# A change to a kernel

A Trainium2 kernel in raw Bass for eight cores. Each change is traced through the code before it is run; then its result is given, and at the end why.

## The inputs

From the reference program:

~~~python
D_MODEL = 1024
BATCH = 8
SEQ = 4096
DEPTH = 1
HEAD_DIM = 64
N_HEADS_DIL = 8
N_HEADS_SB = 8
D_DIL = N_HEADS_DIL * HEAD_DIM
D_SB = N_HEADS_SB * HEAD_DIM
D_MIX = D_DIL + D_SB
D_IN = 3 * D_DIL + 3 * D_SB
D_FF = -(-(8 * D_MODEL) // (3 * 256)) * 256
DILATED_PAIRS = ((128, 1), (512, 4), (2048, 16))
BLOCK = 128
ROPE_THETA = 10000.0
EPS = 1e-6
def setup_inputs(seed: int = 0) -> dict:
    key = jax.random.key(seed)
    ks = jax.random.split(key, 12)
    f32 = jnp.float32
    def gain(k, n):
        return (1.0 + 0.02 * jax.random.normal(k, (DEPTH, n))).astype(f32)
    return {
        "x": jax.random.normal(ks[0], (BATCH, SEQ, D_MODEL), f32),
        "attn_norm_w": gain(ks[1], D_MODEL),
        "w_in": jax.random.normal(ks[2], (DEPTH, D_MODEL, D_IN), f32) * D_MODEL ** -0.5,
        "q_norm_w": gain(ks[3], HEAD_DIM),
        "k_norm_w": gain(ks[4], HEAD_DIM),
        "dil_out_norm_w": gain(ks[5], D_DIL),
        "sb_out_norm_w": gain(ks[6], D_SB),
        "w_out": jax.random.normal(ks[7], (DEPTH, D_MIX, D_MODEL), f32) * D_MIX ** -0.5,
        "ffn_norm_w": gain(ks[8], D_MODEL),
        "w_gate": jax.random.normal(ks[9], (DEPTH, D_MODEL, D_FF), f32) * D_MODEL ** -0.5,
        "w_up": jax.random.normal(ks[10], (DEPTH, D_MODEL, D_FF), f32) * D_MODEL ** -0.5,
        "w_down": jax.random.normal(ks[11], (DEPTH, D_FF, D_MODEL), f32) * D_FF ** -0.5,
    }
~~~

## The kernel

This version passes the check below. Parts that the changes do not touch are left out, as marked.

~~~python
from contextlib import ExitStack
import numpy as np
import concourse.bass as bass
import concourse.mybir as mybir
from concourse.bass_utils import run_bass_kernel_spmd
F32 = mybir.dt.float32
BF16 = mybir.dt.bfloat16
AF = mybir.ActivationFunctionType
ALU = mybir.AluOpType
AX = mybir.AxisListType
S = 4096
D = 1024
NB = S // 128
DFF = 2816
NFC = DFF // 128
EPS = 1e-6
NSTEP = 72
EMAX = 2.0 ** 31
def dil_steps():
    return ([(1, 0, n) for n in range(0, 32, 2)] + [(4, c, n) for c in range(4) for n in range(0, 8, 2)] +
            [(16, c, 0) for c in range(16)])
ND = 48
# ... lines 23 to 41 left out
def proj_first(t):
    a, b = [], []
    if 2 <= t < 10:
        for u in (2 * (t - 2), 2 * (t - 2) + 1):
            a += [("M", u), ("R", u)]
    if t >= 3 and t % 2 and t < 10:
        a.append(("T", (t - 3) // 2))
    if 1 <= t < 9:
        b += [("P", 2 * (t - 1)), ("P", 2 * (t - 1) + 1), ("V", t - 1)]
    return a, b
def sb_steps():
    return [(pi, G, J) for pi in range(4) for G in range(8) for J in range(2 * G + 1, -1, -1)]
def build():
    nc = bass.Bass("TRN2", target_bir_lowering=False)
    def din(name, shape):
        return nc.dram_tensor(name, list(shape), F32, kind="ExternalInput").ap()
    x_d = din("x", [S, D])
    anw_d = din("anw_bc", [128, D])
    fnw_d = din("fnw_bc", [128, D])
# ... lines 61 to 67 left out
    out_d = nc.dram_tensor("out", [S, D], F32, kind="ExternalOutput").ap()
    oA_d = nc.dram_tensor("oA_d", [4, 128, S], BF16).ap()
    es = ExitStack()
    def sb(name, shape, dt, stack=None):
        return (stack or es).enter_context(nc.sbuf_tensor(name, list(shape), dt))
    def sem(name):
        return es.enter_context(nc.semaphore(name))
    pz = es.enter_context(nc.psum_tensor("pz", [128, 2, 2, 512], F32))
    pc = es.enter_context(nc.psum_tensor("pc", [128, 2, 512], F32))
    po = es.enter_context(nc.psum_tensor("po", [128, 2, 512], F32))
    banks = [pz[:, 0, 0, :], pz[:, 0, 1, :], pz[:, 1, 0, :], pz[:, 1, 1, :],
             pc[:, 0, :], pc[:, 1, :], po[:, 0, :], po[:, 1, :]]
    bT = [b.bitcast(BF16) for b in banks]
    ident = sb("ident", [128, 128], BF16)
# ... lines 82 to 85 left out
    wcol = sb("wcol_sb", [128, 8], F32)
# ... lines 87 to 99 left out
    oB = sb("oB", [128, 4, S], BF16)
    e_x = ExitStack()
    qkvX = sb("qkvX", [128, 3, S], BF16, e_x)
    V2X = sb("V2X", [128, NB, 128], BF16, e_x)
    e_x.close()
    oA = sb("oA", [128, 4, S], BF16)
    e_att = ExitStack()
    hT = sb("hT", [128, 8, S], BF16, e_att)
    Wp = sb("Wp", [128, 8, 384], BF16, e_att)
# ... lines 109 to 133 left out
    e_f = ExitStack()
    Wd = sb("Wd", [128, NFC, D], BF16, e_f)
    Wo = sb("Wo", [128, 8, D], BF16, e_f)
    x1 = sb("x1", [128, 4, D], F32, e_f)
    h2T = sb("h2T", [128, 8, 512], BF16, e_f)
    actT = sb("actT", [128, NFC, 512], BF16, e_f)
    ring = [sb(f"ring{i}", [128, 8, 256], BF16, e_f) for i in range(3)]
    fnw = sb("fnw", [128, D], F32, e_f)
    sg = [sb(f"sg{i}", [128, 512], BF16, e_f) for i in range(2)]
    h2 = [sb(f"h2{i}", [128, D], BF16, e_f) for i in range(2)]
    junk2 = sb("junk2", [128, D], BF16, e_f)
    ss2 = sb("ss2", [128, 12], F32, e_f)
    so = [sb(f"so{g}", [128, 512], BF16, e_f) for g in range(2)]
    sot = [sb(f"sot{g}", [128, 512], BF16, e_f) for g in range(2)]
    ro = sb("ro", [128, 24], F32, e_f)
    e_f.close()
    qkv_of = [qkvX, qkvT, qkvX, qkvT]
    V2_of = [V2X, V2, V2X, V2]
    bar = sem("bar")
    w_small = sem("w_small")
# ... lines 154 to 162 left out
    p_V = sem("p_V"); d_vt = sem("d_vt"); p_T = sem("p_T"); d_vr = sem("d_vr")
    p_s = sem("p_s"); a_ex = sem("a_ex"); d_mk = sem("d_mk"); p_pv = sem("p_pv")
    a_cp = sem("a_cp"); d_ad = sem("d_ad"); a_nl = sem("a_nl"); a_ne = sem("a_ne"); d_nm = sem("d_nm")
    oA_out = [sem(f"oA_out{i}") for i in range(2)]; oA_in = sem("oA_in")
    p_pf = sem("p_pf"); a_pf = sem("a_pf"); d_pf = sem("d_pf")
    d_so = sem("d_so"); g_so = sem("g_so"); p_ms = sem("p_ms"); a_ro = sem("a_ro"); d_ro = sem("d_ro"); d_wo = sem("d_wo")
    p_v2 = sem("p_v2"); d_v2 = sem("d_v2"); p_un = sem("p_un"); a_un = sem("a_un"); d_un = sem("d_un")
    p_z = sem("p_z"); a_E = sem("a_E"); d_M = sem("d_M"); d_c = sem("d_c"); d_F = sem("d_F"); d_B = sem("d_B"); d_G = sem("d_G"); a_sp = sem("a_sp"); p_C = sem("p_C")
    a_X = sem("a_X"); d_A = sem("d_A"); p_o = sem("p_o"); d_oB = sem("d_oB")
    w_o = [sem(f"w_o{c}") for c in range(8)]; w_d = [sem("w_d0"), sem("w_d1")]
    x1_in = [sem(f"x1_in{i}") for i in range(4)]
    p_y = sem("p_y"); d_y = sem("d_y"); a_s2 = sem("a_s2"); a_sd2 = sem("a_sd2"); d_r2 = sem("d_r2")
    d_h2 = sem("d_h2"); p_t2 = sem("p_t2"); a_h2 = sem("a_h2")
    w_g = [sem(f"w_g{i}") for i in range(3)]
    p_g = sem("p_g"); p_u = sem("p_u"); a_sg = sem("a_sg"); d_act = sem("d_act")
    p_dn = sem("p_dn"); d_dn = sem("d_dn")
    o_out = [sem(f"o_out{i}") for i in range(4)]
    steps = sb_steps()
    NS = len(steps)
# ... lines 182 to 193 left out
    NU = len(units) // 3
# ... lines 195 to 207 left out
    def pbank(kind, n):
        return po[:, turn_of[(kind, n)] % 2, :]
    def ts(t):
        return slice(t * 512, (t + 1) * 512)
    def blk(t):
        return slice(t * 128, (t + 1) * 128)
    def kb2(J, b):
        return slice(J * 256 + b, J * 256 + b + 255, 2)
    def toks(r, c, n, nblk):
        lo = n * 128 * r + c
        return slice(lo, lo + (128 * nblk - 1) * r + 1, r)
    def qk_ready(g):
        p, k = g // ND, g % ND
        return 16 * p + (2 * (k // 2) + 2 if k < 16 else 16)
    def pe_program(e):
        e.wait_ge(g_mat, 4)
        def turn_free(kind, n):
            k = turn_of[(kind, n)]
            if k >= 2:
                kind2, n2 = turn[k - 2]
                e.wait_ge(left_by[kind2], n2 + 1)
        def project(use):
# ... lines 230 to 253 left out
            else:
                p, ri, g8 = n // 12, n % 12 // 4, n % 4
                r = (1, 4, 16)[ri]
                nb = NB // r
                e.wait_ge(d_vt, 8 * p + (2 * g8 + 2 if ri == 0 else 8))
                for j in range(8):
                    bl = g8 * 8 + j
# ... lines 261 to 330 left out
        nbar = 1
# ... lines 332 to 348 left out
        def last_call_done(qq):
            e.wait_ge(a_pf, 4 * qq)
            e.wait_ge(d_pf, 4 * qq)
# ... lines 352 to 390 left out
        def o(t):
# ... lines 392 to 395 left out
            if first and t:
                e.wait_ge(d_oB, run_of[t])
            for b in range(2):
                for h in range(2):
                    hs = slice(h * 64, (h + 1) * 64)
                    ins = e.matmul(po[hs, 0, q0:512], lhsT=V2_of[pi][:, 2 * J + b, hs], rhs=E2[t % 5][:, b, h, q0:512],
                                   start=first and b == 0, stop=(J == 0 and b == 1), skip_group_check=True)
            ins.then_inc(p_o, 1)
        def unit(n, half):
            pi, kind, t, by, k = units[n]
            if half == 0:
# ... lines 407 to 425 left out
        for t in range(NS + 4):
# ... lines 427 to 434 left out
            if 0 <= t - 1 < NS:
                cum(t - 1)
        e.wait_ge(a_E, NS)
        nbar += 1
        e.drain().then_inc(bar, 1)
        e.wait_ge(bar, 5 * nbar)
        ny = 0
        for t in range(8):
            if t == 0:
                e.wait_ge(d_so, 14)
            else:
                e.wait_ge(g_so, 14 * t)
            for b4 in range(4):
                for g in range(2):
                    ins = e.matmul(banks[2][:, b4 * 2 + g:b4 * 2 + g + 1], lhsT=so[g][:, blk(b4)],
                                   rhs=ones[:, 0:1], start=True, stop=True)
            ins.then_inc(p_ms, 1)
            for b4 in range(4):
                tb = t * 4 + b4
                for half in range(2):
                    for g in range(2):
                        if ny >= 2:
                            e.wait_ge(d_y, ny - 1)
                        if ny == 0:
                            e.wait_ge(d_wo, 4)
                        if ny == 1:
                            e.wait_ge(d_wo, 8)
                        for c in range(4):
                            ins = e.matmul(banks[ny % 2], lhsT=(oA, oB)[g][:, c, blk(tb)], rhs=Wo[:, g * 4 + c, ts(half)],
                                           start=(c == 0), stop=(c == 3))
                        ins.then_inc(p_y, 1)
                        ny += 1
            for b4 in range(4):
                tb = t * 4 + b4
                e.wait_ge(d_h2, tb + 1)
                if b4 == 0:
                    e.wait_ge(a_ro, t + 1)
                if tb >= 2:
                    e.wait_ge(a_h2, tb - 1)
                for c in range(8):
                    ins = e.transpose(bT[2 + tb % 2][:, blk(c)], h2[tb % 2][:, blk(c)], ident[:])
                ins.then_inc(p_t2, 1)
            e.wait_ge(a_h2, 4 * (t + 1))
            for fc in range(NFC):
                n = t * NFC + fc
                rg = n % 3
# ... lines 481 to 489 left out
                for c in range(8):
                    ins = e.matmul(banks[bg + 1], lhsT=ring[rg][:, c, 128:256], rhs=h2T[:, c, :], start=(c == 0), stop=(c == 7))
                ins.then_inc(p_u, 1)
            e.wait_ge(d_act, (t + 1) * NFC)
            if t == 0:
                e.wait_ge(w_d[0], 16)
                e.wait_ge(w_d[1], 16)
            for b4 in range(4):
                for half in range(2):
                    e.wait_ge(d_y, ny - 1)
                    for fc in range(NFC):
                        ins = e.matmul(banks[ny % 2], lhsT=actT[:, fc, blk(b4)], rhs=Wd[:, fc, ts(half)],
                                       start=(fc == 0), stop=(fc == NFC - 1))
                    ins.then_inc(p_y, 1)
                    ny += 1
    def act_program(e):
        def square(U):
            e.wait_ge(p_P, U + 1)
            e.wait_ge(d_qkw, 1)
            if U >= 3:
                e.wait_ge(p_R, U - 2)
                e.wait_ge(g_t1, U - 2)
            e.activation(out=qw[U % 3][:], in_=pbank("P", U), func=AF.Identity, scale=qkw[:, U % 2:U % 2 + 1]).then_inc(a_qw, 1)
            if U >= 2:
                e.wait_ge(p_M, U - 1)
            e.activation(out=sq[U % 2][:], in_=pbank("P", U), func=AF.Square).then_inc(a_sq, 1)
        def root(U):
            e.wait_ge(p_M, U + 1)
            if U >= 2:
                e.wait_ge(d_qk, U - 1)
            e.activation(out=rs[U % 2][:], in_=pbank("M", U), func=AF.Ln, scale=1.0 / 64, bias=EPS).then_inc(a_ln, 1)
            e.wait_ge(a_ln, U + 1)
            e.activation(out=rs[U % 2][:], in_=rs[U % 2][:], func=AF.Exp, scale=-0.5).then_inc(a_rs, 1)
        def mean_square(t):
            for b in range(4):
                tb = t * 4 + b
                e.wait_ge(x_in[tb % 8], 16 * (tb // 8 + 1))
                if tb:
                    e.wait_ge(a_ss, tb)
                e.activation(out=junk[:], in_=xs[tb % 8][:], func=AF.Square, accum_out=ssA[:, tb:tb + 1]).then_inc(a_ss, 1)
            c4 = slice(t * 4, t * 4 + 4)
            e.wait_ge(a_ss, 4 * (t + 1))
            e.activation(out=rsA[:, c4], in_=ssA[:, c4], func=AF.Ln, scale=1.0 / D, bias=EPS).then_inc(a_lnA, 1)
            e.wait_ge(a_lnA, t + 1)
            e.activation(out=rsA[:, c4], in_=rsA[:, c4], func=AF.Exp, scale=-0.5).then_inc(a_rsA, 1)
        mean_square(0)
        for t in range(11):
# ... lines 537 to 544 left out
        for g in range(4 * ND + 11):
            p, k = g // ND, g % ND
            if g < 4 * ND:
# ... lines 548 to 550 left out
                if g >= 4:
                    e.wait_ge(p_pv, g - 3)
                e.activation(out=expS[g % 4][:, :, q0:512], in_=pz[:, g % 2, :, q0:512], func=AF.Exp).then_inc(a_ex, 1)
            if p and 3 <= k < 11:
                m = 8 * (p - 1) + k - 3
# ... lines 556 to 575 left out
        nbar = 1
        e.drain().then_inc(bar, 1)
        e.wait_ge(bar, 5 * nbar)
        def proj_fm(q, dst, scale):
            for t in range(0, 8, 2):
                e.wait_ge(p_pf, 8 * q + t + 1)
                e.activation(out=qkvX[:, dst, ts(t)], in_=banks[0], func=AF.Copy, scale=scale).then_inc(a_pf, 1)
        proj_fm(0, 0, 0.125)
        proj_fm(1, 1, 1.0)
        proj_fm(2, 2, 1.0)
        def E(t):
            pi, G, J = steps[t]
            q0 = 256 if J == 2 * G + 1 else 0
            e.wait_ge(p_z, t + 1)
            if t >= 5:
                e.wait_ge(p_o, t - 4)
            e.activation(out=E2[t % 5][:, :, :, q0:512], in_=pz[:, :, :, q0:512], func=AF.Exp).then_inc(a_E, 1)
        def L(t):
            pi, G, J = steps[t]
            q0 = 256 if J == 2 * G + 1 else 0
            e.wait_ge(d_G, t + 1)
            e.activation(out=L2[t % 3][:, :, q0:512], in_=L2[t % 3][:, :, q0:512], func=AF.Ln, bias=1.0,
                         scale=1.0).then_inc(a_sp, 1)
        def X(t):
            pi, G, J = steps[t]
            q0 = 256 if J == 2 * G + 1 else 0
            e.wait_ge(p_C, t + 1)
            if t >= 2:
                e.wait_ge(d_A, 2 * (t - 1))
            e.activation(out=X2[t % 2][:, :, q0:512], in_=pc[:, :, q0:512], func=AF.Exp, scale=-1.0).then_inc(a_X, 1)
        def unit(n):
            pi, kind, t, by, k = units[n]
            if by == 0:
                e.wait_ge(p_un, n + 1)
                e.activation(out=qkv_of[pi][:, "qkv".index(kind), ts(t)], in_=po[:, 1, :], func=AF.Copy,
                             scale=0.125 if kind == "q" else 1.0).then_inc(a_un, 1)
        for t in range(NS + 2):
            if t < NS:
# ... lines 614 to 620 left out
        nbar += 1
        e.drain().then_inc(bar, 1)
        e.wait_ge(bar, 5 * nbar)
        for t in range(8):
            e.wait_ge(p_ms, t + 1)
            if t:
                e.wait_ge(d_ro, t)
            e.activation(out=ro[:, 0:8], in_=banks[2][:, 0:8], func=AF.Sqrt, scale=1.0 / 512, bias=EPS).then_inc(a_ro, 1)
            for b4 in range(4):
                tb = t * 4 + b4
                e.wait_ge(d_y, t * 24 + 4 * (b4 + 1))
                if tb:
                    e.wait_ge(a_s2, tb)
                if t:
                    e.wait_ge(d_r2, t)
                e.activation(out=junk2[:], in_=x1[:, b4, :], func=AF.Square, accum_out=ss2[:, b4:b4 + 1]).then_inc(a_s2, 1)
            e.wait_ge(a_s2, 4 * (t + 1))
            if t:
                e.wait_ge(d_r2, t)
            e.activation(out=ss2[:, 4:8], in_=ss2[:, 0:4], func=AF.Sqrt, scale=1.0 / D, bias=EPS).then_inc(a_sd2, 1)
            for b4 in range(4):
                tb = t * 4 + b4
                e.wait_ge(p_t2, tb + 1)
                if t and b4 == 0:
                    e.wait_ge(p_u, t * NFC)
                e.activation(out=h2T[:, :, blk(b4)], in_=bT[2 + tb % 2].rearrange("p (c t) -> p c t", t=128),
                             func=AF.Copy).then_inc(a_h2, 1)
            for fc in range(NFC):
                n = t * NFC + fc
                e.wait_ge(p_g, n + 1)
                if n >= 2:
                    e.wait_ge(d_act, n - 1)
                e.activation(out=sg[n % 2][:], in_=banks[4 + (n % 2) * 2], func=AF.Silu).then_inc(a_sg, 1)
    def dve_program(e):
        e.wait_ge(w_small, 48)
        e.tensor_scalar(out=qkw[:, 0:1], in0=qkw[:, 0:1], scalar1=0.125, scalar2=None, op0=ALU.mult).then_inc(d_qkw, 1)
        def sine(U):
            e.wait_ge(p_R, U + 1)
            e.wait_ge(cs_in[U // 2 % 2], 16 * (U // 4 + 1))
            e.tensor_tensor(out=t2[U % 2][:], in0=pbank("R", U), in1=cs[U // 2 % 2][:, 1, :], op=ALU.mult).then_inc(d_t2, 1)
        def rotate(U):
            p, t = U // 16, U % 16 // 2
            e.wait_ge(g_t1, U + 1)
            e.wait_ge(d_t2, U + 1)
            e.tensor_tensor(out=t1[U % 2][:], in0=t1[U % 2][:], in1=t2[U % 2][:], op=ALU.add).then_inc(d_t1, 1)
            e.wait_ge(a_rs, U + 1)
            e.wait_ge(d_t1, U + 1)
            if p >= 2 and U % 16 == 0:
                e.wait_ge(p_s, ND * (p - 1))
            e.tensor_tensor(out=qk[p % 2][:, U % 2, ts(t)], in0=t1[U % 2][:], in1=rs[U % 2][:], op=ALU.mult).then_inc(d_qk, 1)
        def v_tile(n):
            e.wait_ge(p_V, n + 1)
            if n >= 8 and n % 8 == 0:
                e.wait_ge(p_T, 12 * (n // 8))
            e.tensor_copy(out=vT[:, ts(n % 8)], in_=pbank("V", n)).then_inc(d_vt, 1)
        def v_rows(n):
            A, g8 = n // 4, n % 4
            e.wait_ge(p_T, n + 1)
            if A >= 2 and g8 == 0:
                e.wait_ge(p_pv, 16 * (A - 1))
            e.tensor_copy(out=Vr[A % 2][:, g8 * 8:(g8 + 1) * 8, :],
                          in_=pbank("T", n).bitcast(BF16).rearrange("p (j d) -> p j d", d=128)).then_inc(d_vr, 1)
        for t in range(11):
# ... lines 684 to 690 left out
            if t < 8:
                e.wait_ge(a_rsA, t + 1)
                for b in range(4):
# ... lines 694 to 696 left out
                    e.scalar_tensor_tensor(out=hn[b][:], in0=xs[tb % 8][:], scalar=rsA[:, tb:tb + 1],
                                           in1=anw[:], op0=ALU.mult, op1=ALU.mult).then_inc(d_hn, 1)
            for kind, n in behind:
                if kind == "V":
                    v_tile(n)
            if t < 8:
                for b in range(4):
                    tb = t * 4 + b
                    e.wait_ge(p_tA, tb + 1)
                    e.tensor_copy(out=hT[:, :, blk(tb)], in_=bT[b].rearrange("p (c t) -> p c t", t=128)).then_inc(d_hT, 1)
        for g in range(4 * ND + 11):
            p, k = g // ND, g % ND
# ... lines 709 to 745 left out
        nbar = 1
        e.drain().then_inc(bar, 1)
        e.wait_ge(bar, 5 * nbar)
        def proj_fm(q, dst, scale):
            for t in range(1, 8, 2):
                e.wait_ge(p_pf, 8 * q + t + 1)
                e.tensor_scalar(out=qkvX[:, dst, ts(t)], in0=banks[1], scalar1=scale, scalar2=None,
                                op0=ALU.mult).then_inc(d_pf, 1)
# ... lines 754 to 760 left out
        def store_o(t):
            pi, G, J = steps[t]
            if J == 0:
                e.wait_ge(p_o, t + 1)
                e.tensor_copy(out=oB[:, pi, ts(G)], in_=po[:, 0, :]).then_inc(d_oB, 1)
        def A(t, b):
            if not 0 <= t < NS:
                return
            pi, G, J = steps[t]
            q0 = 256 if J == 2 * G + 1 else 0
            E = E2[t % 5][:, b, :, q0:512]
            e.wait_ge(a_X, t + 1)
            e.tensor_tensor(out=E, in0=E, in1=X2[t % 2][:, :, q0:512], op=ALU.mult).then_inc(d_A, 1)
        def EG(t):
            pi, G, J = steps[t]
            q0 = 256 if J == 2 * G + 1 else 0
            E = E2[t % 5]
# ... lines 778 to 781 left out
            if J >= 2 * G:
                e.wait_ge(d_c, 2 * t + 2)
                ev = E[:, :, :, q0:q0 + 256]
                e.tensor_tensor(out=ev, in0=ev, in1=sbm[:].rearrange("p (b q) -> p b q", b=2).unsqueeze(2)
                                .to_broadcast([128, 2, 2, 256]), op=ALU.mult).then_inc(d_M, 1)
                e.wait_ge(d_M, diag_upto[t + 1])
            else:
# ... lines 789 to 791 left out
            e.tensor_scalar(out=F2[:, :, q0:512], in0=E[:, 0, :, q0:512], scalar1=1.0, scalar2=None,
                            op0=ALU.add).then_inc(d_F, 1)
            A(t - 3, 0)
            e.wait_ge(d_c, 2 * t + 2)
            e.wait_ge(d_F, t + 1)
            e.tensor_tensor(out=E[:, 1, :, q0:512], in0=F2[:, :, q0:512], in1=E[:, 1, :, q0:512],
                            op=ALU.mult).then_inc(d_B, 1)
            A(t - 3, 1)
            e.wait_ge(d_B, t + 1)
            if t >= 3:
                e.wait_ge(p_C, t - 1)
            e.tensor_tensor(out=L2[t % 3][:, :, q0:512], in0=E[:, 0, :, q0:512], in1=E[:, 1, :, q0:512],
                            op=ALU.add).then_inc(d_G, 1)
        def unit(n):
            pi, kind, t, by, k = units[n]
            if by == 1:
                e.wait_ge(p_un, n + 1)
                if kind == "T":
                    e.tensor_copy(out=V2_of[pi][:, t * 8:(t + 1) * 8, :],
                                  in_=po[:, 1, :].bitcast(BF16).rearrange("p (j d) -> p j d", d=128)).then_inc(d_un, 1)
                else:
                    e.tensor_copy(out=qkv_of[pi][:, 1, ts(t)], in_=po[:, 1, :]).then_inc(d_un, 1)
        for t in range(NS + 4):
            if t < NS:
                EG(t)
            else:
                A(t - 3, 0)
                A(t - 3, 1)
            if t >= 4:
                store_o(t - 4)
            if t - 1 in unit_at:
                unit(unit_at[t - 1])
        nbar += 1
        e.drain().then_inc(bar, 1)
        e.wait_ge(bar, 5 * nbar)
        ny = 0
        e.wait_ge(w_small, 64)
        e.wait_ge(oA_in, 64)
        for k in range(7):
            for g in range(2):
                o_t = (oA, oB)[g][:, (k + 1) // 2, 0:512]
                if k >= 2 and k % 2 == 1:
                    e.wait_ge(d_so, 2 * k - 1 + g)
                if k == 0:
                    e.tensor_tensor(out=so[g][:], in0=o_t, in1=o_t, op=ALU.mult).then_inc(d_so, 1)
                elif k % 2 == 1:
                    e.tensor_tensor(out=sot[g][:], in0=o_t, in1=o_t, op=ALU.mult).then_inc(d_so, 1)
                else:
                    e.wait_ge(d_so, 2 * k - 1 + g)
                    e.tensor_tensor(out=so[g][:], in0=so[g][:], in1=sot[g][:], op=ALU.add).then_inc(d_so, 1)
        for c in range(8):
            e.wait_ge(w_o[c], 16)
            e.tensor_scalar(out=Wo[:, c, :], in0=Wo[:, c, :], scalar1=wcol[:, c:c + 1], scalar2=None,
                            op0=ALU.mult).then_inc(d_wo, 1)
        for t in range(8):
            e.wait_ge(a_ro, t + 1)
            if t:
                e.wait_ge(d_y, t * 24 - 8)
            e.reciprocal(out=ro[:, 8:16], in_=ro[:, 0:8]).then_inc(d_ro, 1)
            e.wait_ge(d_ro, t + 1)
            for b4 in range(4):
                e.wait_ge(x1_in[b4], 16 * (t + 1))
                for half in range(2):
                    for g in range(2):
                        e.wait_ge(p_y, ny + 1)
                        if g:
                            e.wait_ge(d_y, ny)
                        e.scalar_tensor_tensor(out=x1[:, b4, ts(half)], in0=banks[ny % 2],
                                               scalar=ro[:, 8 + b4 * 2 + g:9 + b4 * 2 + g], in1=x1[:, b4, ts(half)],
                                               op0=ALU.mult, op1=ALU.add).then_inc(d_y, 1)
                        ny += 1
            e.wait_ge(a_sd2, t + 1)
            e.reciprocal(out=ss2[:, 8:12], in_=ss2[:, 4:8]).then_inc(d_r2, 1)
            e.wait_ge(d_r2, t + 1)
            for b4 in range(4):
                tb = t * 4 + b4
                if tb >= 2:
                    e.wait_ge(p_t2, tb - 1)
                e.scalar_tensor_tensor(out=h2[tb % 2][:], in0=x1[:, b4, :], scalar=ss2[:, 8 + b4:9 + b4], in1=fnw[:],
                                       op0=ALU.mult, op1=ALU.mult).then_inc(d_h2, 1)
            for fc in range(NFC):
                n = t * NFC + fc
                e.wait_ge(p_u, n + 1)
                e.wait_ge(a_sg, n + 1)
                if t and fc == 0:
                    e.wait_ge(p_y, t * 24)
                e.tensor_tensor(out=actT[:, fc, :], in0=banks[5 + (n % 2) * 2], in1=sg[n % 2][:], op=ALU.mult).then_inc(d_act, 1)
            for b4 in range(4):
                for half in range(2):
                    e.wait_ge(p_y, ny + 1)
                    e.tensor_tensor(out=x1[:, b4, ts(half)], in0=banks[ny % 2], in1=x1[:, b4, ts(half)],
                                    op=ALU.add).then_inc(d_y, 1)
                    ny += 1
    def pool_program(e):
        def keep(ap, pattern, base, cm, cmp):
            return e.affine_select(out=ap, in_=ap, pattern=pattern, base=base, channel_multiplier=cm,
                                   compare_op=cmp, fill=0.0).then_inc(c_cut, 1)
# ... lines 889 to 905 left out
        for h in (0, 64):
            e.tensor_scalar(out=rot[:, h:h + 32], in0=ident[:, h + 32:h + 64], scalar1=-1.0, scalar2=None,
                            op0=ALU.mult).then_inc(g_mat, 1)
            e.tensor_copy(out=rot[:, h + 32:h + 64], in_=ident[:, h:h + 32]).then_inc(g_mat, 1)
        e.wait_ge(g_mat, 4)
        def cosine(U):
            e.wait_ge(a_qw, U + 1)
            e.wait_ge(cs_in[U // 2 % 2], 16 * (U // 4 + 1))
            if U >= 2:
                e.wait_ge(d_qk, U - 1)
            e.tensor_tensor(out=t1[U % 2][:], in0=qw[U % 3][:], in1=cs[U // 2 % 2][:, 0, :], op=ALU.mult).then_inc(g_t1, 1)
        for U in range(16):
            cosine(U)
        for g in range(4 * ND + 12):
# ... lines 920 to 928 left out
            if p and 4 <= k < 12:
                m = 8 * (p - 1) + k - 4
                e.wait_ge(d_nm, m + 1)
                e.dma_start(out=oA_d[p - 1][:, ts(k - 4)], in_=oAt[m % 2][:]).then_inc(oA_out[m % 2], 16)
        e.wait_ge(p_V, 32)
        e.wait_ge(p_P, 64)
        e.dma_start(out=Wp[:], in_=wp_d[4].rearrange("(c p) e -> p c e", p=128)).then_inc(w_p, 16)
        nbar = 1
        e.drain().then_inc(bar, 1)
        e.wait_ge(bar, 5 * nbar)
        for pi in range(1, 4):
            if pi == 1:
# ... lines 941 to 945 left out
        for c in range(8):
            e.dma_start(out=Wo[:, c, :], in_=wout_d[blk(c), :]).then_inc(w_o[c], 16)
        for q in range(2):
            e.dma_start(out=Wd[:, q * 11:(q + 1) * 11, :],
                        in_=wd_d[q * 1408:(q + 1) * 1408, :].rearrange("(f p) d -> p f d", p=128)).then_inc(w_d[q], 16)
        e.wait_ge(oA_out[0], 16 * 16)
        e.wait_ge(oA_out[1], 16 * 16)
        e.wait_ge(p_o, 3 * NSTEP)
        for p in range(4):
            e.dma_start(out=oA[:, p, :], in_=oA_d[p]).then_inc(oA_in, 16)
        nbar += 1
        e.drain().then_inc(bar, 1)
        e.wait_ge(bar, 5 * nbar)
        for n in range(8 * NFC):
            if 3 <= n % NFC < 10 and n // NFC < 7:
                t = n // NFC + 1
                k = n % NFC - 3
                for g in range(2):
                    m = 14 * (t - 1) + 2 * k + g
                    o_t = (oA, oB)[g][:, (k + 1) // 2, ts(t)]
                    if k == 0:
                        e.wait_ge(p_ms, t)
                        e.tensor_tensor(out=so[g][:], in0=o_t, in1=o_t, op=ALU.mult).then_inc(g_so, 1)
                    elif k % 2 == 1:
                        if m >= 3:
                            e.wait_ge(g_so, m - 1)
                        e.tensor_tensor(out=sot[g][:], in0=o_t, in1=o_t, op=ALU.mult).then_inc(g_so, 1)
                    else:
                        e.wait_ge(g_so, m - 1)
                        e.tensor_tensor(out=so[g][:], in0=so[g][:], in1=sot[g][:], op=ALU.add).then_inc(g_so, 1)
            if n >= 3:
                e.wait_ge(p_u, n - 2)
            e.dma_start(out=ring[n % 3][:], in_=wgu_d[n % NFC].rearrange("p (c j) -> p c j", j=256)).then_inc(w_g[n % 3], 16)
    def sp_program(e):
        for tb in range(NB):
            if tb >= 8:
                e.wait_ge(d_hn, tb - 7)
            e.dma_start(out=xs[tb % 8][:], in_=x_d[blk(tb), :]).then_inc(x_in[tb % 8], 16)
            if tb == 3:
                e.dma_start(out=anw[:], in_=anw_d).then_inc(w_small, 16)
                e.dma_start(out=wcol[:], in_=wcol_d).then_inc(w_small, 16)
                e.dma_start(out=qkw[:], in_=qkw_d).then_inc(w_small, 16)
                for T in range(2):
                    e.dma_start(out=cs[T][:], in_=rope_d[:, :, ts(T)]).then_inc(cs_in[T], 16)
            if tb % 4 == 3 and tb >= 16:
                T = tb // 4 - 2
                e.wait_ge(g_t1, 2 * (T - 1))
                e.wait_ge(d_t2, 2 * (T - 1))
                e.dma_start(out=cs[T % 2][:], in_=rope_d[:, :, ts(T % 8)]).then_inc(cs_in[T % 2], 16)
        for T in range(6, 32):
            e.wait_ge(g_t1, 2 * (T - 1))
            e.wait_ge(d_t2, 2 * (T - 1))
            e.dma_start(out=cs[T % 2][:], in_=rope_d[:, :, ts(T % 8)]).then_inc(cs_in[T % 2], 16)
        for nbar in (1, 2):
            e.drain().then_inc(bar, 1)
            e.wait_ge(bar, 5 * nbar)
        e.dma_start(out=fnw[:], in_=fnw_d).then_inc(w_small, 16)
        for t in range(8):
            for b4 in range(4):
                tb = t * 4 + b4
                if t:
                    e.wait_ge(o_out[b4], 16 * t)
                e.dma_start(out=x1[:, b4, :], in_=x_d[blk(tb), :]).then_inc(x1_in[b4], 16)
            for b4 in range(4):
                tb = t * 4 + b4
                e.wait_ge(d_y, t * 24 + 16 + 2 * (b4 + 1))
                e.dma_start(out=out_d[blk(tb), :], in_=x1[:, b4, :]).then_inc(o_out[b4], 16)
        for b4 in range(4):
            e.wait_ge(o_out[b4], 16 * 8)
    with nc.Block() as block:
        @block.tensor
        def _(e):
            pe_program(e)
        @block.scalar
        def _(e):
            act_program(e)
        @block.vector
        def _(e):
            dve_program(e)
        @block.gpsimd
        def _(e):
            pool_program(e)
        @block.sync
        def _(e):
            sp_program(e)
    es.close()
    return nc
def make_inputs(x, attn_norm_w, w_in, q_norm_w, k_norm_w, dil_out_norm_w, sb_out_norm_w,
# ... lines 1034 to 1054 left out
    rope = np.stack([np.tile(np.cos(ang).T, (4, 1)), np.tile(np.sin(ang).T, (4, 1))], axis=1).astype(f)
# ... lines 1056 to 1068 left out
_NC_CACHE = {}
def kernel(**inputs):
    in_maps = make_inputs(**inputs)
    if "nc" not in _NC_CACHE:
        _NC_CACHE["nc"] = build()
    nc = _NC_CACHE["nc"]
    res = run_bass_kernel_spmd(nc, in_maps, core_ids=list(range(8)))
    return np.stack([np.asarray(r["out"], np.float32) for r in res.results], axis=0)
~~~

## The check

Each version is built for the chip and then run in the instruction-level simulator with its race detector on. The run must end, and the outputs must be finite and agree with the reference within bounds. A version can fail by a data race, a semaphore race, a deadlock, NaN or inf, wrong values, a read of memory that it has not written, or a refusal by the build. The simulator fills memory that was never written with NaN and refuses most reads of bytes that still belong to an earlier tile.

## Change 1, to the kernel above

~~~diff
--- before.py
+++ after.py
@@ -102,7 +102,11 @@
     qkvX = sb("qkvX", [128, 3, S], BF16, e_x)
     V2X = sb("V2X", [128, NB, 128], BF16, e_x)
     e_x.close()
-    oA = sb("oA", [128, 4, S], BF16)
+    xf0 = sb("xf0", [128, 4, D], F32)
+    oAr = [sb(f"oAr{i}", [128, 4, 512], BF16) for i in range(2)]
+    so = [sb(f"so{g}", [128, 512], BF16) for g in range(2)]
+    sot = [sb(f"sot{g}", [128, 512], BF16) for g in range(2)]
+    fnw = sb("fnw", [128, D], F32)
     e_att = ExitStack()
     hT = sb("hT", [128, 8, S], BF16, e_att)
     Wp = sb("Wp", [128, 8, 384], BF16, e_att)
@@ -134,17 +138,14 @@
     e_f = ExitStack()
     Wd = sb("Wd", [128, NFC, D], BF16, e_f)
     Wo = sb("Wo", [128, 8, D], BF16, e_f)
-    x1 = sb("x1", [128, 4, D], F32, e_f)
+    x1 = [xf0, sb("xf1", [128, 4, D], F32, e_f)]
     h2T = sb("h2T", [128, 8, 512], BF16, e_f)
     actT = sb("actT", [128, NFC, 512], BF16, e_f)
     ring = [sb(f"ring{i}", [128, 8, 256], BF16, e_f) for i in range(3)]
-    fnw = sb("fnw", [128, D], F32, e_f)
     sg = [sb(f"sg{i}", [128, 512], BF16, e_f) for i in range(2)]
-    h2 = [sb(f"h2{i}", [128, D], BF16, e_f) for i in range(2)]
+    h2 = [sb(f"h2{i}", [128, D], BF16, e_f) for i in range(4)]
     junk2 = sb("junk2", [128, D], BF16, e_f)
     ss2 = sb("ss2", [128, 12], F32, e_f)
-    so = [sb(f"so{g}", [128, 512], BF16, e_f) for g in range(2)]
-    sot = [sb(f"sot{g}", [128, 512], BF16, e_f) for g in range(2)]
     ro = sb("ro", [128, 24], F32, e_f)
     e_f.close()
     qkv_of = [qkvX, qkvT, qkvX, qkvT]
@@ -163,9 +164,9 @@
     p_V = sem("p_V"); d_vt = sem("d_vt"); p_T = sem("p_T"); d_vr = sem("d_vr")
     p_s = sem("p_s"); a_ex = sem("a_ex"); d_mk = sem("d_mk"); p_pv = sem("p_pv")
     a_cp = sem("a_cp"); d_ad = sem("d_ad"); a_nl = sem("a_nl"); a_ne = sem("a_ne"); d_nm = sem("d_nm")
-    oA_out = [sem(f"oA_out{i}") for i in range(2)]; oA_in = sem("oA_in")
+    oA_out = [sem(f"oA_out{i}") for i in range(2)]; oA_in = [sem(f"oA_in{i}") for i in range(2)]; w_fnw = sem("w_fnw")
     p_pf = sem("p_pf"); a_pf = sem("a_pf"); d_pf = sem("d_pf")
-    d_so = sem("d_so"); g_so = sem("g_so"); p_ms = sem("p_ms"); a_ro = sem("a_ro"); d_ro = sem("d_ro"); d_wo = sem("d_wo")
+    g_so = sem("g_so"); p_ms = sem("p_ms"); a_ro = sem("a_ro"); d_ro = sem("d_ro"); d_wo = sem("d_wo")
     p_v2 = sem("p_v2"); d_v2 = sem("d_v2"); p_un = sem("p_un"); a_un = sem("a_un"); d_un = sem("d_un")
     p_z = sem("p_z"); a_E = sem("a_E"); d_M = sem("d_M"); d_c = sem("d_c"); d_F = sem("d_F"); d_B = sem("d_B"); d_G = sem("d_G"); a_sp = sem("a_sp"); p_C = sem("p_C")
     a_X = sem("a_X"); d_A = sem("d_A"); p_o = sem("p_o"); d_oB = sem("d_oB")
@@ -213,6 +214,8 @@
         return slice(t * 128, (t + 1) * 128)
     def kb2(J, b):
         return slice(J * 256 + b, J * 256 + b + 255, 2)
+    def wo_end(t):
+        return 24 * t + 8 if t else 16
     def toks(r, c, n, nblk):
         lo = n * 128 * r + c
         return slice(lo, lo + (128 * nblk - 1) * r + 1, r)
@@ -439,31 +442,28 @@
         e.drain().then_inc(bar, 1)
         e.wait_ge(bar, 5 * nbar)
         ny = 0
-        for t in range(8):
+        def out_proj(t):
+            nonlocal ny
+            e.wait_ge(g_so, 14 * (t + 1))
             if t == 0:
-                e.wait_ge(d_so, 14)
-            else:
-                e.wait_ge(g_so, 14 * t)
+                e.wait_ge(d_wo, 8)
             for b4 in range(4):
                 for g in range(2):
                     ins = e.matmul(banks[2][:, b4 * 2 + g:b4 * 2 + g + 1], lhsT=so[g][:, blk(b4)],
                                    rhs=ones[:, 0:1], start=True, stop=True)
             ins.then_inc(p_ms, 1)
             for b4 in range(4):
-                tb = t * 4 + b4
                 for half in range(2):
                     for g in range(2):
                         if ny >= 2:
                             e.wait_ge(d_y, ny - 1)
-                        if ny == 0:
-                            e.wait_ge(d_wo, 4)
-                        if ny == 1:
-                            e.wait_ge(d_wo, 8)
                         for c in range(4):
-                            ins = e.matmul(banks[ny % 2], lhsT=(oA, oB)[g][:, c, blk(tb)], rhs=Wo[:, g * 4 + c, ts(half)],
+                            o_t = oB[:, c, blk(t * 4 + b4)] if g else oAr[t % 2][:, c, blk(b4)]
+                            ins = e.matmul(banks[ny % 2], lhsT=o_t, rhs=Wo[:, g * 4 + c, ts(half)],
                                            start=(c == 0), stop=(c == 3))
                         ins.then_inc(p_y, 1)
                         ny += 1
+        def turn_h(t):
             for b4 in range(4):
                 tb = t * 4 + b4
                 e.wait_ge(d_h2, tb + 1)
@@ -472,8 +472,11 @@
                 if tb >= 2:
                     e.wait_ge(a_h2, tb - 1)
                 for c in range(8):
-                    ins = e.transpose(bT[2 + tb % 2][:, blk(c)], h2[tb % 2][:, blk(c)], ident[:])
+                    ins = e.transpose(bT[2 + tb % 2][:, blk(c)], h2[b4][:, blk(c)], ident[:])
                 ins.then_inc(p_t2, 1)
+        out_proj(0)
+        turn_h(0)
+        for t in range(8):
             e.wait_ge(a_h2, 4 * (t + 1))
             for fc in range(NFC):
                 n = t * NFC + fc
@@ -490,11 +493,15 @@
                 for c in range(8):
                     ins = e.matmul(banks[bg + 1], lhsT=ring[rg][:, c, 128:256], rhs=h2T[:, c, :], start=(c == 0), stop=(c == 7))
                 ins.then_inc(p_u, 1)
+            if t < 7:
+                out_proj(t + 1)
             e.wait_ge(d_act, (t + 1) * NFC)
             if t == 0:
                 e.wait_ge(w_d[0], 16)
                 e.wait_ge(w_d[1], 16)
             for b4 in range(4):
+                if b4 == 3 and t < 7:
+                    turn_h(t + 1)
                 for half in range(2):
                     e.wait_ge(d_y, ny - 1)
                     for fc in range(NFC):
@@ -621,19 +628,19 @@
         nbar += 1
         e.drain().then_inc(bar, 1)
         e.wait_ge(bar, 5 * nbar)
-        for t in range(8):
+        def norm(t):
             e.wait_ge(p_ms, t + 1)
             if t:
                 e.wait_ge(d_ro, t)
             e.activation(out=ro[:, 0:8], in_=banks[2][:, 0:8], func=AF.Sqrt, scale=1.0 / 512, bias=EPS).then_inc(a_ro, 1)
             for b4 in range(4):
                 tb = t * 4 + b4
-                e.wait_ge(d_y, t * 24 + 4 * (b4 + 1))
+                e.wait_ge(d_y, wo_end(t) - 12 + 4 * b4)
                 if tb:
                     e.wait_ge(a_s2, tb)
                 if t:
                     e.wait_ge(d_r2, t)
-                e.activation(out=junk2[:], in_=x1[:, b4, :], func=AF.Square, accum_out=ss2[:, b4:b4 + 1]).then_inc(a_s2, 1)
+                e.activation(out=junk2[:], in_=x1[t % 2][:, b4, :], func=AF.Square, accum_out=ss2[:, b4:b4 + 1]).then_inc(a_s2, 1)
             e.wait_ge(a_s2, 4 * (t + 1))
             if t:
                 e.wait_ge(d_r2, t)
@@ -645,12 +652,16 @@
                     e.wait_ge(p_u, t * NFC)
                 e.activation(out=h2T[:, :, blk(b4)], in_=bT[2 + tb % 2].rearrange("p (c t) -> p c t", t=128),
                              func=AF.Copy).then_inc(a_h2, 1)
+        norm(0)
+        for t in range(8):
             for fc in range(NFC):
                 n = t * NFC + fc
                 e.wait_ge(p_g, n + 1)
                 if n >= 2:
                     e.wait_ge(d_act, n - 1)
                 e.activation(out=sg[n % 2][:], in_=banks[4 + (n % 2) * 2], func=AF.Silu).then_inc(a_sg, 1)
+            if t < 7:
+                norm(t + 1)
     def dve_program(e):
         e.wait_ge(w_small, 48)
         e.tensor_scalar(out=qkw[:, 0:1], in0=qkw[:, 0:1], scalar1=0.125, scalar2=None, op0=ALU.mult).then_inc(d_qkw, 1)
@@ -817,6 +828,10 @@
             else:
                 A(t - 3, 0)
                 A(t - 3, 1)
+                for c in (2 * (t - NS), 2 * (t - NS) + 1):
+                    e.wait_ge(w_o[c], 16)
+                    e.tensor_scalar(out=Wo[:, c, :], in0=Wo[:, c, :], scalar1=wcol[:, c:c + 1], scalar2=None,
+                                    op0=ALU.mult).then_inc(d_wo, 1)
             if t >= 4:
                 store_o(t - 4)
             if t - 1 in unit_at:
@@ -825,28 +840,11 @@
         e.drain().then_inc(bar, 1)
         e.wait_ge(bar, 5 * nbar)
         ny = 0
-        e.wait_ge(w_small, 64)
-        e.wait_ge(oA_in, 64)
-        for k in range(7):
-            for g in range(2):
-                o_t = (oA, oB)[g][:, (k + 1) // 2, 0:512]
-                if k >= 2 and k % 2 == 1:
-                    e.wait_ge(d_so, 2 * k - 1 + g)
-                if k == 0:
-                    e.tensor_tensor(out=so[g][:], in0=o_t, in1=o_t, op=ALU.mult).then_inc(d_so, 1)
-                elif k % 2 == 1:
-                    e.tensor_tensor(out=sot[g][:], in0=o_t, in1=o_t, op=ALU.mult).then_inc(d_so, 1)
-                else:
-                    e.wait_ge(d_so, 2 * k - 1 + g)
-                    e.tensor_tensor(out=so[g][:], in0=so[g][:], in1=sot[g][:], op=ALU.add).then_inc(d_so, 1)
-        for c in range(8):
-            e.wait_ge(w_o[c], 16)
-            e.tensor_scalar(out=Wo[:, c, :], in0=Wo[:, c, :], scalar1=wcol[:, c:c + 1], scalar2=None,
-                            op0=ALU.mult).then_inc(d_wo, 1)
-        for t in range(8):
+        def add_out(t):
+            nonlocal ny
             e.wait_ge(a_ro, t + 1)
             if t:
-                e.wait_ge(d_y, t * 24 - 8)
+                e.wait_ge(d_y, wo_end(t - 1))
             e.reciprocal(out=ro[:, 8:16], in_=ro[:, 0:8]).then_inc(d_ro, 1)
             e.wait_ge(d_ro, t + 1)
             for b4 in range(4):
@@ -856,32 +854,41 @@
                         e.wait_ge(p_y, ny + 1)
                         if g:
                             e.wait_ge(d_y, ny)
-                        e.scalar_tensor_tensor(out=x1[:, b4, ts(half)], in0=banks[ny % 2],
-                                               scalar=ro[:, 8 + b4 * 2 + g:9 + b4 * 2 + g], in1=x1[:, b4, ts(half)],
+                        e.scalar_tensor_tensor(out=x1[t % 2][:, b4, ts(half)], in0=banks[ny % 2],
+                                               scalar=ro[:, 8 + b4 * 2 + g:9 + b4 * 2 + g], in1=x1[t % 2][:, b4, ts(half)],
                                                op0=ALU.mult, op1=ALU.add).then_inc(d_y, 1)
                         ny += 1
             e.wait_ge(a_sd2, t + 1)
             e.reciprocal(out=ss2[:, 8:12], in_=ss2[:, 4:8]).then_inc(d_r2, 1)
             e.wait_ge(d_r2, t + 1)
-            for b4 in range(4):
-                tb = t * 4 + b4
-                if tb >= 2:
-                    e.wait_ge(p_t2, tb - 1)
-                e.scalar_tensor_tensor(out=h2[tb % 2][:], in0=x1[:, b4, :], scalar=ss2[:, 8 + b4:9 + b4], in1=fnw[:],
-                                       op0=ALU.mult, op1=ALU.mult).then_inc(d_h2, 1)
+        def norm_x(t, b4):
+            if t:
+                e.wait_ge(p_t2, t * 4 + b4 - 3)
+            e.scalar_tensor_tensor(out=h2[b4][:], in0=x1[t % 2][:, b4, :], scalar=ss2[:, 8 + b4:9 + b4], in1=fnw[:],
+                                   op0=ALU.mult, op1=ALU.mult).then_inc(d_h2, 1)
+        e.wait_ge(w_fnw, 16)
+        add_out(0)
+        for b4 in range(4):
+            norm_x(0, b4)
+        for t in range(8):
             for fc in range(NFC):
                 n = t * NFC + fc
                 e.wait_ge(p_u, n + 1)
                 e.wait_ge(a_sg, n + 1)
                 if t and fc == 0:
-                    e.wait_ge(p_y, t * 24)
+                    e.wait_ge(p_y, wo_end(t) + 8)
                 e.tensor_tensor(out=actT[:, fc, :], in0=banks[5 + (n % 2) * 2], in1=sg[n % 2][:], op=ALU.mult).then_inc(d_act, 1)
-            for b4 in range(4):
-                for half in range(2):
-                    e.wait_ge(p_y, ny + 1)
-                    e.tensor_tensor(out=x1[:, b4, ts(half)], in0=banks[ny % 2], in1=x1[:, b4, ts(half)],
-                                    op=ALU.add).then_inc(d_y, 1)
-                    ny += 1
+            if t < 7:
+                add_out(t + 1)
+                norm_x(t + 1, 0)
+                norm_x(t + 1, 1)
+            for k in range(8):
+                e.wait_ge(p_y, ny + 1)
+                x_t = x1[t % 2][:, k // 2, ts(k % 2)]
+                e.tensor_tensor(out=x_t, in0=banks[ny % 2], in1=x_t, op=ALU.add).then_inc(d_y, 1)
+                ny += 1
+                if t < 7 and k < 2:
+                    norm_x(t + 1, 2 + k)
     def pool_program(e):
         def keep(ap, pattern, base, cm, cmp):
             return e.affine_select(out=ap, in_=ap, pattern=pattern, base=base, channel_multiplier=cm,
@@ -948,31 +955,34 @@
         for q in range(2):
             e.dma_start(out=Wd[:, q * 11:(q + 1) * 11, :],
                         in_=wd_d[q * 1408:(q + 1) * 1408, :].rearrange("(f p) d -> p f d", p=128)).then_inc(w_d[q], 16)
-        e.wait_ge(oA_out[0], 16 * 16)
-        e.wait_ge(oA_out[1], 16 * 16)
-        e.wait_ge(p_o, 3 * NSTEP)
-        for p in range(4):
-            e.dma_start(out=oA[:, p, :], in_=oA_d[p]).then_inc(oA_in, 16)
+        def squares(t, k):
+            for g in range(2):
+                m = 14 * t + 2 * k + g
+                o_t = oB[:, (k + 1) // 2, ts(t)] if g else oAr[t % 2][:, (k + 1) // 2, :]
+                if k == 0:
+                    if t:
+                        e.wait_ge(p_ms, t)
+                    e.tensor_tensor(out=so[g][:], in0=o_t, in1=o_t, op=ALU.mult).then_inc(g_so, 1)
+                elif k % 2 == 1:
+                    if m >= 3:
+                        e.wait_ge(g_so, m - 1)
+                    e.tensor_tensor(out=sot[g][:], in0=o_t, in1=o_t, op=ALU.mult).then_inc(g_so, 1)
+                else:
+                    e.wait_ge(g_so, m - 1)
+                    e.tensor_tensor(out=so[g][:], in0=so[g][:], in1=sot[g][:], op=ALU.add).then_inc(g_so, 1)
+        e.wait_ge(oA_in[0], 16)
+        e.wait_ge(d_oB, 25)
+        for k in range(7):
+            squares(0, k)
         nbar += 1
         e.drain().then_inc(bar, 1)
         e.wait_ge(bar, 5 * nbar)
         for n in range(8 * NFC):
             if 3 <= n % NFC < 10 and n // NFC < 7:
                 t = n // NFC + 1
-                k = n % NFC - 3
-                for g in range(2):
-                    m = 14 * (t - 1) + 2 * k + g
-                    o_t = (oA, oB)[g][:, (k + 1) // 2, ts(t)]
-                    if k == 0:
-                        e.wait_ge(p_ms, t)
-                        e.tensor_tensor(out=so[g][:], in0=o_t, in1=o_t, op=ALU.mult).then_inc(g_so, 1)
-                    elif k % 2 == 1:
-                        if m >= 3:
-                            e.wait_ge(g_so, m - 1)
-                        e.tensor_tensor(out=sot[g][:], in0=o_t, in1=o_t, op=ALU.mult).then_inc(g_so, 1)
-                    else:
-                        e.wait_ge(g_so, m - 1)
-                        e.tensor_tensor(out=so[g][:], in0=so[g][:], in1=sot[g][:], op=ALU.add).then_inc(g_so, 1)
+                if n % NFC == 3:
+                    e.wait_ge(oA_in[t % 2], 16 * (t // 2 + 1))
+                squares(t, n % NFC - 3)
             if n >= 3:
                 e.wait_ge(p_u, n - 2)
             e.dma_start(out=ring[n % 3][:], in_=wgu_d[n % NFC].rearrange("p (c j) -> p c j", j=256)).then_inc(w_g[n % 3], 16)
@@ -996,20 +1006,34 @@
             e.wait_ge(g_t1, 2 * (T - 1))
             e.wait_ge(d_t2, 2 * (T - 1))
             e.dma_start(out=cs[T % 2][:], in_=rope_d[:, :, ts(T % 8)]).then_inc(cs_in[T % 2], 16)
-        for nbar in (1, 2):
-            e.drain().then_inc(bar, 1)
-            e.wait_ge(bar, 5 * nbar)
-        e.dma_start(out=fnw[:], in_=fnw_d).then_inc(w_small, 16)
+        nbar = 1
+        e.drain().then_inc(bar, 1)
+        e.wait_ge(bar, 5 * nbar)
+        e.wait_ge(oA_out[0], 16 * 16)
+        e.wait_ge(oA_out[1], 16 * 16)
+        e.wait_ge(p_o, 3 * NSTEP)
+        for t in range(2):
+            e.dma_start(out=oAr[t][:], in_=oA_d[:, :, ts(t)].rearrange("c p t -> p c t")).then_inc(oA_in[t], 16)
+        e.dma_start(out=fnw[:], in_=fnw_d).then_inc(w_fnw, 16)
+        for b4 in range(4):
+            e.dma_start(out=x1[0][:, b4, :], in_=x_d[blk(b4), :]).then_inc(x1_in[b4], 16)
+        nbar += 1
+        e.drain().then_inc(bar, 1)
+        e.wait_ge(bar, 5 * nbar)
+        for b4 in range(4):
+            e.dma_start(out=x1[1][:, b4, :], in_=x_d[blk(4 + b4), :]).then_inc(x1_in[b4], 16)
         for t in range(8):
+            if t < 6:
+                e.wait_ge(p_y, wo_end(t))
+                e.dma_start(out=oAr[t % 2][:], in_=oA_d[:, :, ts(t + 2)].rearrange("c p t -> p c t")).then_inc(oA_in[t % 2], 16)
             for b4 in range(4):
                 tb = t * 4 + b4
-                if t:
-                    e.wait_ge(o_out[b4], 16 * t)
-                e.dma_start(out=x1[:, b4, :], in_=x_d[blk(tb), :]).then_inc(x1_in[b4], 16)
-            for b4 in range(4):
-                tb = t * 4 + b4
-                e.wait_ge(d_y, t * 24 + 16 + 2 * (b4 + 1))
-                e.dma_start(out=out_d[blk(tb), :], in_=x1[:, b4, :]).then_inc(o_out[b4], 16)
+                e.wait_ge(d_y, (wo_end(t + 1) if t < 7 else wo_end(t) + 8) + 2 * (b4 + 1))
+                e.dma_start(out=out_d[blk(tb), :], in_=x1[t % 2][:, b4, :]).then_inc(o_out[b4], 16)
+            if t < 6:
+                for b4 in range(4):
+                    e.wait_ge(o_out[b4], 16 * (t + 1))
+                    e.dma_start(out=x1[t % 2][:, b4, :], in_=x_d[blk((t + 2) * 4 + b4), :]).then_inc(x1_in[b4], 16)
         for b4 in range(4):
             e.wait_ge(o_out[b4], 16 * 8)
     with nc.Block() as block:
~~~

### Trace

1. The hunks, in order.
   - Allocation: `oA` becomes `xf0`, `oAr[2]`, `so`, `sot`, `fnw`. In `e_f`, `x1` becomes `[xf0, xf1]`, `h2` grows to four, and `fnw`, `so`, `sot` leave.
   - Semaphores: `oA_in` becomes two, `w_fnw` is new, `d_so` goes. `wo_end` is new.
   - PE: `out_proj` and `turn_h`; `out_proj(t + 1)` goes after gate/up of t, and `turn_h(t + 1)` before the last down block. Banks 0 to 3.
   - ACT: `norm(t)`, run one tile ahead.
   - DVE: `Wo` is scaled in trips NS to NS+3; `add_out`, `norm_x`, and down adds over k.
   - Pool: `squares(0, k)` before barrier 2, the rest inside the ring loop.
   - SP: loads `oAr`, `fnw`, `x1[0]` before barrier 2 and `x1[1]` after it; new store and reload loop.

2. Space. `oA` took 4·4096·2 = 32 KiB. The replacements take 16 + 8 + 2 + 2 + 4 = 32 KiB. `e_f` changes by −4 (`fnw`) +4 (`h2`) −4 (`so`, `sot`) = −4 KiB. The total does not grow.

3. Aliasing. The old `oA` lay over the closed `e_x`: `qkvX` 24 KiB and `V2X` 8 KiB. Do the new tenants arrive too early? SP has `e.wait_ge(p_o, 3 * NSTEP)`, 216, ahead of its loads. `V2_of[pi]` and `qkv_of[pi]` for pi=3 are `V2` and `qkvT`, so o(215) is the last reader of the X buffers; the tensor-engine page of the Trainium skill states that matmuls complete in program order. Pool writes `so` only after `oA_in[0] >= 16`, which comes from a DMA behind that wait. `xf1` lies in `e_f` and is loaded after barrier 2. This closes.

4. `oAr` contents. SP waits both `oA_out` at 256; m runs 0..31, 16 stores on each, so `oA_d` is complete. Source `[:, :, ts(t)]` rearranged to p, c, t is [128, 4, 512], bf16 to bf16 with no cast, legal from SP. Slot t%2 is refilled after `p_y >= wo_end(t)`. Pool's reads are also done then, since `out_proj(t)` began with `g_so >= 14(t+1)`. Each `oA_in[i]` has one load in flight: `squares` waits 16, then 32, before PE can allow the next.

5. Squares. t=0: `d_oB >= 25` is 8·3+1, the store of pi=3, G=0, so all four `oB` slices for tokens 0..511 exist. k=1, g=0 gives m=2, with no earlier reader of `sot[0]`. k=2 gives m=4 and waits 3, which covers `sot[0]`. k=3 gives m=6 and waits 5, which covers its reader. t=1, k=0 waits `p_ms >= 1`, freeing `so`. t=7 ends with g_so=112=14·8. Closed by `e.wait_ge(g_so, m - 1)`.

6. Scaling of `Wo`. Trips NS..NS+3 give c = 0..7, each behind `w_o[c] >= 16`. `wcol` belongs to the first three `w_small` loads and DVE waited 48. Pool issues the `Wo` loads before any wait added here; lines 941 to 945 are left out. PE waits `d_wo >= 8` in `out_proj(0)`.

7. Counts of `ny`. PE: out_proj(0) 0..15; out_proj(1) 16..31; down(0) 32..39; out_proj(2) 40..55; down(1) 56..63; out_proj(7) ends at 176, down(6) at 184, down(7) at 192. `wo_end` gives 16, 32, 56, 176. DVE consumes in the same order. ACT at t=1 waits 20, 24, 28, 32, right for four rows. SP stores at t=0 wait 34..40, at t=7 186..192. `actT` reuse at t=1 waits p_y 40, the end of down(0). Banks 0 and 1 are freed by `d_y >= ny-1`. All agree.

8. Banks 2 and 3. The ms matmuls for t+1 overwrite bank 2 after `a_h2 >= 4(t+1)`, so ACT has read the transposes. Transposes for t+1 wait `a_ro >= t+2` and `a_h2 >= tb-1`. No overlap.

9. Deadlock? PE's `out_proj(t+1)` needs squares at n%22 in 3..9, whose waits are `p_ms` of the previous tile and an `oAr` load issued earlier. DVE's `add_out(t+1)` waits `a_sd2`, which ACT reaches before its transposes. `turn_h(t+1)` needs d_h2 for rows 2 and 3, produced after k=0 and 1, while PE has issued k=0..5. `norm_x(1, 0)` waits `p_t2 >= 1`, already met. ACT's h2T write waits `p_u >= (t+1)·22`, already issued. No cycle.

10. `x1` loads. Before barrier 2: `x1[0][:, b4, :]` with `.then_inc(x1_in[b4], 16)`. After it: `x1[1][:, b4, :]`, again on `x1_in[b4]`. Does anything see the first load land before the second starts? Between them SP has only `e.drain()` and the barrier wait. Pool's pre-barrier wait on `oA_in[0]` covers another DMA. The only wait on `x1_in` is DVE's `e.wait_ge(x1_in[b4], 16 * (t + 1))`, at t=0 value 16, inside `add_out(0)`, after barrier 2. No edge leads from that wait to SP's second issue.

11. Can the drain close it? Drain is described as waiting for the engine to go idle; the DMA runs on the SDMA engines, and the Trainium skill's DMA page names the full semaphore count as the ordering available. It also says that two DMAs in flight on one semaphore can meet a wait early with the later one's increments, and that completion is not FIFO per issuing engine. So for each b4, `x1_in >= 16` can be reached by part of load 0 plus part of load 1, or by load 1 alone. DVE would then read `x1[0]` as residual before it has landed.

12. Do later loads share this? Load t+2 follows `o_out[b4] >= 16(t+1)`, which follows down(t), which follows `add_out(t+1)` and its wait at 16(t+2). Those are ordered. `o_out` leaves stores 6 and 7 together in flight, but the only wait then is the total of 128. The fault is confined to the first pair. The head start before the barrier probably lands load 0 in time, so values may well be right, but the semaphore relation is unordered on every schedule.

13. Forecast. Counts, space, aliasing and slot reuse close. The remaining defect is `x1_in[b4]`, formerly one load at a time behind `o_out`, now given two loads with a wait at 16 that either can satisfy. The race detector is expected to report a semaphore race there; a data race on `x1[0]` is the second reading, and a pass remains possible if the drain or queue order counts as an ordering.

Verdict before the run: it fails with a semaphore race (chance of passing: 27 in 100).

### Result

The version failed with a semaphore race.

~~~text
SemaphoreRace: DVE (I-28782) waits for semaphore $188 x1_in0 >= 16, which can be met by SP (I-31028) (incremented it to 16) and also by SP (I-31034) (incremented it to 32): on hardware the wait may pass after either.
~~~

## Trying a fix

Steps 10 to 12 found this: DVE (I-28782) waits `x1_in0 >= 16`; SP's `x1[0]` load (I-31028) reaches 16 and its `x1[1]` load (I-31034) reaches 32, unordered. SP must observe each row's first count before reusing its semaphore. This covers all four rows without new semaphores.

~~~diff
--- before.py
+++ after.py
@@ -1022,4 +1022,5 @@
         e.wait_ge(bar, 5 * nbar)
         for b4 in range(4):
+            e.wait_ge(x1_in[b4], 16)
             e.dma_start(out=x1[1][:, b4, :], in_=x_d[blk(4 + b4), :]).then_inc(x1_in[b4], 16)
         for t in range(8):
~~~

The second increment is now ordered after the one that DVE's wait at 16 counts, on all four rows. Each load was issued before the barrier and depends on nothing after it, so the new wait closes no cycle. Counts and space are unchanged, and later reloads follow the store behind DVE's earlier wait. The remaining risk is a second race that this one hid, perhaps against left-out lines; the recount of the other semaphores makes that the smaller chance. Chance of passing: 86 in 100.

The patched version passed the check.

The pass confirms that the wait at 16 before each `x1[1]` load removes the reported race and that no further failure shows; the patched version was not run on a chip. The patch cures the fault. It gives up the overlap of one row's `x1[0]` and `x1[1]` loads, and SP's later issues wait too. A semaphore per buffer, as `oA_in` has, is another place to mend.

## Why change 1 failed

The rule is in the Trainium skill's DMA page: two DMAs in flight on one semaphore can satisfy a wait before the first has landed. That page reports stale reads on trn2, so a chip could read `x1[0]` too early; how often that would happen here is not measured. The original kernel was protected by `if t: e.wait_ge(o_out[b4], 16 * t)` before each reload, since that store follows DVE's use of the earlier load.

The trace in hindsight. The forecast was right. Steps 10 and 11 decided it. Step 10 holds, and so does step 11's case of 16 reached by part of load 0 plus part of load 1, which is enough for the fault. Its other case, 16 reached by load 1 alone, goes further than the DMA page supports: each engine's increment lands only after that engine's earlier writes, and the two loads have the same shape and 128 partitions, so they use the same 16 engines. The failing run settles the doubt that step 11 raises and step 13 leaves open: SP's drain and barrier did not keep the checker from reporting the race. Step 12's claim that later loads are ordered agrees with the patched version, which keeps the `o_out` wait for them and passes. Step 12's "probably lands load 0 in time" is a guess that neither run tests. Step 6 touched left-out Pool lines and said so; nothing in the verdict rests on them.

To carry over. When a single buffer becomes two and its first loads are prefetched, check that each wait for an earlier load's count, or the landing of the loads that it counts, precedes the issue of the next load on that semaphore; a drain on SP and the barrier do not order the completions of SP's DMAs.
